# A change to a kernel

A Trainium2 kernel in raw Bass. Each change is traced through the code before it is run; then its result is given, and at the end why.

## The inputs

From the reference program:

~~~python
D_MODEL = 1024
BATCH = 1
SEQ = 512
DEPTH = 2
HEAD_DIM = 64
ATTN_HQ = 8
ATTN_HKV = 2
ATTN_GROUP = ATTN_HQ // ATTN_HKV
WINDOW = 128
ATTN_BLOCK = 128
ROT_DIM = HEAD_DIM // 4
ROPE_THETA = 500000.0
DN_H = 4
DN_DK = 64
DN_DV = 64
DN_CONV = 4
DN_CHUNK = 64
CV_GROUPS = 4
CV_C = CV_GROUPS * HEAD_DIM
CV_K = 31
ATTN_QW = ATTN_HQ * HEAD_DIM
ATTN_KVW = ATTN_HKV * HEAD_DIM
DN_KW = DN_H * DN_DK
DN_VW = DN_H * DN_DV
D_MIX = ATTN_QW + DN_VW + CV_C
IN_SIZES = (ATTN_QW, ATTN_KVW, ATTN_KVW, DN_KW, DN_KW, DN_VW, DN_H, DN_H, DN_VW, 2 * CV_C)
N_IN = ATTN_QW + 2 * ATTN_KVW + 2 * DN_KW + 2 * DN_VW + 2 * DN_H + 2 * CV_C
D_FF = 2816
N_EXPERTS = 8
TOP_K = 2
D_FF_EXPERT = 1024
N_DENSE = (DEPTH + 1) // 2
N_MOE = DEPTH // 2
EPS = 1e-6
kernel_name = 'hymba_style_swa_deltanet_conformer_moe_adaln'
~~~

The reference program's inputs, by name, type and shape:

~~~text
x: float32 [1, 512, 1024]
c: float32 [1, 1024]
positions: int32 [1, 512]
ada_w: float32 [2, 2, 1024, 3072]
ada_b: float32 [2, 2, 3072]
norm_mix_g: float32 [2, 1024]
norm_ffn_g: float32 [2, 1024]
w_in: float32 [2, 1024, 2312]
attn_sinks: float32 [2, 8]
dn_conv_w: float32 [2, 4, 768]
dn_a_log: float32 [2, 4]
dn_dt_bias: float32 [2, 4]
dn_norm_g: float32 [2, 64]
cv_dw_w: float32 [2, 31, 256]
cv_dw_b: float32 [2, 256]
cv_ln_g: float32 [2, 256]
cv_ln_b: float32 [2, 256]
w_out: float32 [2, 1024, 1024]
ffn_w_gate: float32 [1, 1024, 2816]
ffn_w_up: float32 [1, 1024, 2816]
ffn_w_down: float32 [1, 2816, 1024]
router_w: float32 [1, 1024, 8]
router_b: float32 [1, 8]
moe_w_gate: float32 [1, 8, 1024, 1024]
moe_w_up: float32 [1, 8, 1024, 1024]
moe_w_down: float32 [1, 8, 1024, 1024]
final_norm_g: float32 [1024]
~~~

## The kernel

This version passes the check below. Parts that the changes do not touch are left out, as marked.

~~~python
import numpy as np
import concourse.bass as bass
from concourse import mybir
from contextlib import ExitStack
F32 = mybir.dt.float32
F32R = mybir.dt.float32r
I32 = mybir.dt.int32
ALU = mybir.AluOpType
ACT = mybir.ActivationFunctionType
AX = mybir.AxisListType
P = 128
D = 1024
S = 512
DC = D // P
# ... lines 15 to 22 left out
D_FF = 2816
FC = D_FF // P
NE = 8
FE = 1024 // P
N_IN_TILES = 18
EPS = 1e-6
NEG = -1.0e30
Q0, K0, V0, DQ, DK, DV, DZ, CA, CB = 0, 4, 5, 6, 8, 10, 12, 14, 16
C_COLS = {}
_at = 0
# ... lines 33 to 39 stand in the diff
P_COLS = {}
_at = 0
for _n, _w in (("adab", 96), ("ng", 4 * DC), ("fg", DC), ("c", DC), ("wba", DEPTH * DC * 8), ("dtb", DEPTH),
# ... lines 43 to 47 left out
N_PAR = _at
T_IN = [0, 70 + 16]
T_OUT = [18, 70 + 16 + 18]
# ... lines 51 to 64 stand in the diff
        lo, hi = C_COLS[name]
        c[:a.shape[0], lo:hi] = a.reshape(a.shape[0], hi - lo)
    p = np.arange(P)
# ... lines 68 to 90 left out
    put("reset", np.tile((np.arange(S) % 64 != 0) * 1.0, (P, 1)))
# ... lines 92 to 100 left out
    put("invf", np.where(d < ROT, inv[d % (ROT // 2)], 0.0)[:, None])
    put("rotm", (d < ROT)[:, None] * 1.0)
    put("nrotm", (d >= ROT)[:, None] * 1.0)
# ... lines 104 to 111 stand in the diff
            return stack.enter_context(nc.sbuf_tensor(name, [P] + shape, dt))
        sems = {}
        def sem(name):
            if name not in sems:
                sems[name] = ctx.enter_context(nc.semaphore(name))
            return sems[name]
# ... lines 118 to 120 left out
        hhi = sb("hhi", [DC, S], F32R)
        hlo = sb("hlo", [DC, S], F32R)
# ... lines 123 to 125 left out
        mod = sb("mod", [96])
        sclg = sb("sclg", [4, DC])
        small = sb("small", [256])
        cosb = sb("cosb", [S])
        sinb = sb("sinb", [S])
        rstd = sb("rstd", [S])
        with ExitStack() as room:
            scr = sb("scr", [17 * 1024], stack=room)
            proj = sb("proj", [N_IN_TILES, S], stack=room)
# ... lines 135 to 140 left out
        with ExitStack() as room:
            ghi = sb("ghi", [FC, S], F32R, stack=room)
            glo = sb("glo", [FC, S], F32R, stack=room)
# ... lines 144 to 154 stand in the diff
            lo, hi = C_COLS[name]
            return cst[0:rows, lo:hi]
        def PR(name, n=0, w=1, rows=P):
# ... lines 158 to 188 left out
        ROTT = unit(6, 3)[:, 0:5 * S].rearrange("p (c s) -> p c s", c=5)
# ... lines 190 to 195 left out
        def _(sp):
            sp.dma_start(cst[:], consts).then_inc(sem("inputs_in"), 16)
            sp.dma_start(par[:], params).then_inc(sem("inputs_in"), 16)
            sp.dma_start(x[:], xT.rearrange("(c p) s -> p c s", p=P)).then_inc(sem("inputs_in"), 16)
            sp.dma_start(posi[:], pos.partition_broadcast(P)).then_inc(sem("inputs_in"), 16)
            def load_ada(i, j, first=False):
                if not first:
                    sp.wait_ge(sem("ada_acc"), 4 * i + j - 3)
# ... lines 204 to 207 left out
            for j in range(2):
                sp.dma_start(raw[:, j, 0:DC * P], w8[j, :, :]).then_inc(sem(f"tile_in{j}"), 16)
# ... lines 210 to 212 left out
            def load_tile(src, n, slot, g, width):
                sp.wait_ge(sem("lo_ready"), g - 1)
                sp.dma_start(raw[:, slot, 0:width], src[bass.ds(n, 1), :, :].rearrange("a p n -> p (a n)"))\
                    .then_inc(sem(f"tile_in{slot}"), 16)
            with sp.Fori(1, T_DN0 // 2) as i:
                for j in range(2):
                    load_tile(w8, 2 * i + j, j, 2 * i + j, DC * P)
# ... lines 220 to 228 stand in the diff
        @block.gpsimd
# ... lines 230 to 235 stand in the diff
            with pe.Fori(0, 12) as i:
                for j in range(4):
                    pe.wait_ge(sem("ada_acc"), 4 * i + j + 1)
# ... lines 239 to 243 left out
                pe.wait_ge(sem("sq_ready"), s + 1)
# ... lines 245 to 247 left out
            def tile(g, slot, b, rhs_hi, rhs_lo, k0, kn, start, stop):
                pe.wait_ge(sem("lo_ready"), g + 1)
                n = 0
                for k in range(kn):
                    w_hi = whi[:, slot, k * P:(k + 1) * P]
                    w_lo = wlo[:, slot, k * P:(k + 1) * P]
                    for a, r in ((w_hi, rhs_hi), (w_hi, rhs_lo), (w_lo, rhs_hi)):
                        ins = pe.matmul(ps[:, b, :], a, r[:, k0 + k, :], start=(start and n == 0),
                                        stop=(stop and n == 3 * kn - 1))
                        n += 1
                ins.then_inc(sem("tile_done"), 1)
            def pairs(iters, g0, u0, rhs_hi, rhs_lo, base=0, ubase=0, hidden=None):
                with pe.Fori(0, iters) as i:
                    for j in range(2):
                        if hidden is not None and j == 0:
                            pe.wait_ge(sem("glo_ready"), hidden)
                        pe.wait_ge(sem(f"bank_free{j}"), u0 + ubase + i)
                        tile(g0 + base + 2 * i + j, j, j, rhs_hi, rhs_lo, 0, DC, True, True)
            def h_ready(s):
                pe.wait_ge(sem("h_ready"), 8 * s + 8)
            for layer in range(DEPTH):
# ... lines 269 to 391 left out
                for n in range(2):
                    ins = pe.matmul(ps[:, 3, :], C("ones"), proj[:, CB + n, :], start=(n == 0), stop=(n == 1))
                ins.then_inc(sem("cvar_done"), 1)
# ... lines 395 to 402 stand in the diff
                        for j in range(2):
                            pe.wait_ge(sem(f"bank_free{j}"), U_DN0 + i)
                            for half in range(2):
# ... lines 406 to 427 stand in the diff
            count = {}
            def mark(ins, name, n=1):
                count[name] = count.get(name, 0) + n
                ins.then_inc(sem(name), 1)
                act.wait_ge(sem(name), count[name])
            def split(slot, g, use, width=DC * P):
                act.wait_ge(sem(f"tile_in{slot}"), use)
                if not (isinstance(g, int) and g < 2):
                    act.wait_ge(sem("tile_done"), g - 1)
                act.activation(whi[:, slot, 0:width], raw[:, slot, 0:width], ACT.Copy).then_inc(sem("hi_ready"), 1)
# ... lines 438 to 444 stand in the diff
                act.wait_ge(sem("ssum_ready"), s + 1)
                act.activation(rstd[:], ps[:, 2, :], ACT.Sqrt, scale=1.0 / D, bias=C("eps")).then_inc(sem("rms_ready"), 1)
                if s == 4:
                    return
                for k in range(DC):
# ... lines 450 to 456 stand in the diff
            act.activation(sinb[:], ang[:, 2, :], ACT.Sin).then_inc(sem("sincos"), 1)
            act.activation(cosb[:], ang[:, 3, :], ACT.Sin).then_inc(sem("sincos"), 1)
# ... lines 459 to 461 left out
            for layer in range(DEPTH):
                v = layer + 1
                norm(2 * layer)
                g0 = T_IN[layer]
                with act.Fori(0, 9) as i:
                    for j in range(2):
                        split(j, g0 + 2 * i + j + 2, 16 * i + 8 * g0 + 32)
                        act.wait_ge(sem("tile_done"), g0 + 2 * i + j + 1)
                        act.activation(proj[:, bass.ds(2 * i + j, 1), :], ps[:, j:j + 1, :], ACT.Copy)\
                            .then_inc(sem(f"bank_free{j}"), 1)
                for j in range(2):
                    act.wait_ge(sem(f"bank_free{j}"), U_IN[layer] + 9)
                for n in range(4):
# ... lines 475 to 485 left out
                    for a in range(2):
# ... lines 487 to 489 left out
                        act.activation(PT[:, :, lo // P:2, :],
                                       ps[:, 4:6, :].rearrange("p b (c k q) -> p (b c) k q", c=2, k=2)[:, :, lo // P:2, :],
                                       ACT.Copy).then_inc(sem("pt_ready"), 1)
# ... lines 493 to 500 left out
                act.activation(unit(11, 2)[:, 0:1024], ps[:, 2:4, :].rearrange("p b n -> p (b n)"), ACT.Sqrt,
                               scale=64.0, bias=C("eps64"))
                act.activation(unit(11, 2)[:, 1024:2048], ps[:, 4:6, :].rearrange("p b n -> p (b n)"), ACT.Sqrt,
                               bias=C("eps")).then_inc(sem("dn_norm_ready"), 1)
# ... lines 505 to 520 left out
                act.activation(UC, ps[:, 0:2, :].rearrange("p b n -> p (b n)"), ACT.Copy).then_inc(sem("uc_ready"), 1)
# ... lines 522 to 524 left out
                act.activation(unit(10), ps[:, 0:2, :].rearrange("p b n -> p (b n)"), ACT.Sqrt, scale=1.0 / 64,
                               bias=C("eps")).then_inc(sem("orms_ready"), 1)
                act.wait_ge(sem("cxc_ready"), v)
                act.activation(proj[:, CB:CB + 2, :], proj[:, 6:8, :], ACT.Square).then_inc(sem("csq_ready"), 1)
                act.wait_ge(sem("cvar_done"), v)
                act.activation(rstd[:], ps[:, 3, :], ACT.Sqrt, scale=1.0 / 256, bias=C("eps")).then_inc(sem("crms_ready"), 1)
                act.wait_ge(sem("cn_ready"), v)
                for n in range(2):
                    mark(act.activation(proj[:, 6 + n, :], proj[:, 6 + n, :], ACT.Silu,
                                        scale=PR("lng", layer * 2 + n), bias=PR("lnb", layer * 2 + n)), "cy_ready")
                act.wait_ge(sem("yd_ready"), v)
                act.activation(hhi[:], proj[:, 0:8, :], ACT.Copy).then_inc(sem("yhi_ready"), 1)
                g0 = T_OUT[layer]
# ... lines 538 to 541 left out
                def gate_up(g0, k0, u0, off=0, uoff=0):
                    def step(i, j, width):
                        split(j, g0 + off + 2 * i + j + 2, 16 * i + 8 * (g0 + off) + 32, width)
                    def one(i, width):
                        step(i, 0, width)
                        act.wait_ge(sem("tile_done"), g0 + off + 2 * i + 1)
# ... lines 548 to 557 stand in the diff
                    one = gate_up(T_GU0, 0, U_GU0)
                    with act.Fori(0, FC - 1) as i:
                        one(i, DC * P)
                    with act.Fori(FC - 1, FC) as i:
                        one(i, KD * P)
                    with act.Fori(0, 7) as i:
                        for j in range(2):
                            split(j, T_DN0 + 2 * i + j + 2, 16 * i + 8 * T_DN0 + 32, KD * P)
# ... lines 566 to 580 stand in the diff
            count = {}
            here = [0]
            def link(ins):
                here[0] += 1
                ins.then_inc(sem("dve_step"), 1)
                dve.wait_ge(sem("dve_step"), here[0])
            def mark(ins, name):
                count[name] = count.get(name, 0) + 1
                ins.then_inc(sem(name), 1)
                dve.wait_ge(sem(name), count[name])
            def tt(out, a, b, op=ALU.mult):
                return dve.tensor_tensor(out, a, b, op)
            def stt(out, a, s, b, op0=ALU.mult, op1=ALU.add):
                return dve.scalar_tensor_tensor(out=out, in0=a, scalar=s, in1=b, op0=op0, op1=op1)
            def split(slot, g, width=DC * P):
                dve.wait_ge(sem("hi_ready"), g + 1)
                dve.tensor_tensor(wlo[:, slot, 0:width], raw[:, slot, 0:width], whi[:, slot, 0:width].bitcast(F32),
                                  ALU.subtract).then_inc(sem("lo_ready"), 1)
            def norm(s):
                dve.wait_ge(sem("rms_ready"), s + 1)
                link(dve.reciprocal(rstd[:], rstd[:]))
                if s == 4:
                    for k in range(DC):
                        stt(h[:, k, :], x[:, k, :], PR("fg", k), rstd[:], ALU.mult, ALU.mult).then_inc(sem("out_ready"), 1)
# ... lines 605 to 610 stand in the diff
            dve.wait_ge(sem("inputs_in"), 64)
            two_pi = 2 * np.pi
            c1 = 6.28125
            c2 = float(np.float32(np.round((two_pi - c1) * 2 ** 17) / 2 ** 17))
# ... lines 615 to 660 left out
            for layer in range(DEPTH):
                v = layer + 1
                norm(2 * layer)
                g0 = T_IN[layer]
                with dve.Fori(0, 9) as i:
                    for j in range(2):
                        split(j, g0 + 2 * i + j + 2)
# ... lines 668 to 676 stand in the diff
                for n in range(4):
                    lo = P if n == 0 else 0
                    w = 256 - lo
# ... lines 680 to 698 left out
                for n in range(6):
                    o = unit(0, 3)[:, n * S:(n + 1) * S]
                    src = proj[:, DQ + n, :]
                    w = lambda k: PR("dconv", (layer * 6 + n) * 4 + k)
                    link(dve.tensor_scalar(o, src, w(3), None, ALU.mult))
                    for k in (2, 1, 0):
                        d = 3 - k
                        if (n, k) == (5, 0):
                            stt(o[:, d:], src[:, :S - d], w(k), o[:, d:]).then_inc(sem("dconv_done"), 1)
# ... lines 708 to 714 left out
                def taps(m):
                    for _ in range(min(m, len(tap_list))):
                        d, n = tap_list.pop(0)
                        o = proj[:, 6 + n, :]
                        src = proj[:, CA + n, :]
# ... lines 720 to 821 left out
                def residual(n, j, done, gate, uses):
                    dve.wait_ge(sem("tile_done"), done)
                    dve.wait_ge(sem(f"bank_free{j}"), uses)
                    stt(x[:, bass.ds(n, 1), :], ps[:, j:j + 1, :], mod[:, bass.ds(n + gate, 1)], x[:, bass.ds(n, 1), :])\
                        .then_inc(sem(f"bank_free{j}"), 1)
                g0 = T_OUT[layer]
                with dve.Fori(0, 4) as i:
                    for j in range(2):
                        split(j, g0 + 2 * i + j + 2)
                        residual(2 * i + j, j, g0 + 2 * i + j + 1, layer * 48 + 16, U_OUT[layer] + i)
# ... lines 832 to 849 stand in the diff
                if layer == 0:
                    with dve.Fori(0, FC - 1) as i:
# ... lines 852 to 863 left out
                    for j in range(2):
                        dve.wait_ge(sem(f"bank_free{j}"), X_USES[2])
                else:
                    def slot(n):
                        return logit[:, n * 32:(n + 1) * 32].rearrange("p (t e) -> p t e", t=4)
                    def four(n):
                        return small[:, 204 + 4 * n:208 + 4 * n]
                    def wide(ap):
                        return ap.unsqueeze(2).broadcast_to([P, 4, NE])
# ... lines 873 to 875 left out
                    for n, (src, hot) in enumerate(((0, 3), (4, 5))):
# ... lines 877 to 879 left out
                        link(dve.tensor_reduce(four(3), slot(1), AX.X, ALU.max))
                        link(tt(slot(hot), slot(1), wide(four(3)), ALU.is_equal))
# ... lines 882 to 911 stand in the diff
def _tiles(w):
    k, n = w.shape
    return w.reshape(k // P, P, n // P, P).transpose(2, 1, 0, 3).reshape(n // P, P, k)
def kernel(**inputs):
# ... lines 916 to 922 left out
    tiles = []
    for layer in range(DEPTH):
        tiles.append(_tiles(a["w_in"][layer][:, in_cols]))
        tiles.append(_tiles(a["w_out"][layer][out_rows]))
# ... lines 927 to 938 stand in the diff
    params = np.zeros((P, N_PAR), np.float32)
    def put(name, v):
        lo, hi = P_COLS[name]
        params[:v.shape[0], lo:hi] = v.reshape(v.shape[0], hi - lo)
# ... lines 943 to 952 left out
    put("dng", np.tile(a["dn_norm_g"].T, (2, 1)))
    put("cconv", a["cv_dw_w"].reshape(DEPTH, CV_K, 2, P).transpose(3, 0, 2, 1))
    for name, key in (("cb", "cv_dw_b"), ("lng", "cv_ln_g"), ("lnb", "cv_ln_b")):
        put(name, a[key].reshape(DEPTH, 2, P).transpose(2, 0, 1))
    put("rw", a["router_w"][0].reshape(DC, P, NE).transpose(1, 0, 2))
# ... lines 958 to 964 stand in the diff
    args = [nc.dram_tensor(f"in_{k}", v.shape, mybir.dt.from_np(v.dtype), kind="ExternalInput").ap()
            for k, v in arrays.items()]
# ... lines 967 to 970 left out
~~~

## The check

Each version is built for the chip and then run in the instruction-level simulator with its race detector on. The run must end, and the outputs must be finite and agree with the reference within bounds. A version can fail by a data race, a semaphore race, a deadlock, NaN or inf, wrong values, a read of memory that it has not written, or a refusal by the build. The simulator fills memory that was never written with NaN and refuses most reads of bytes that still belong to an earlier tile.

## Change 1, to the kernel above

~~~diff
--- before.py
+++ after.py
@@ -33,7 +33,7 @@
 for _n, _w in (("ident", 128), ("ones", 128), ("bones", 128), ("rot", 128), ("istk", 64), ("amask", 256),
                ("mincT", 64), ("bd", 128), ("lev", 6 * 128), ("lev1c", 64), ("reset", 512),
                ("selb", 256), ("selg", 256), ("invf", 1), ("rotm", 1), ("nrotm", 1),
-               ("eps", 1), ("eps64", 1), ("rank", 8)):
+               ("eps", 1), ("eps64", 1), ("rank", 8), ("before", 128), ("iota", 128), ("part", 1), ("blocks", 16 * 8)):
     C_COLS[_n] = (_at, _at + _w)
     _at += _w
 N_CONST = _at
@@ -51,14 +51,18 @@
 T_GU0 = 26
 T_DN0 = 70
 T_MOE = 70 + 16 + 26
-T_END = T_MOE + NE * 24
+NB = 2 * S // P + NE - 1
+NT = 24
+NUN = NT // 2
+UNITS = [("g", 0, 0), ("g", 0, 4), ("u", 0, 0), ("u", 0, 4), ("g", 1, 0), ("g", 1, 4), ("u", 1, 0), ("u", 1, 4),
+         ("d", 0, 0), ("d", 1, 0), ("d", 0, 4), ("d", 1, 4)]
 KD = FC // 2
 U_IN = [1, 1 + 9 + 4 + 22 + 4]
 U_OUT = [1 + 9, U_IN[1] + 9]
 U_GU0 = U_OUT[0] + 4
 U_DN0 = U_GU0 + 22
 U_MOE = U_OUT[1] + 4
-X_USES = [1, U_GU0, U_IN[1], U_MOE, U_MOE + NE * 12]
+X_USES = [1, U_GU0, U_IN[1], U_MOE]
 def constants():
     c = np.zeros((P, N_CONST), np.float32)
     def put(name, a):
@@ -104,8 +108,12 @@
     put("eps", np.full((P, 1), EPS))
     put("eps64", np.full((P, 1), 64 * EPS))
     put("rank", np.tile(8.0 - np.arange(8), (P, 1)))
+    put("before", (p[:, None] < p[None, :]) * 1.0)
+    put("iota", np.tile(p * 1.0, (P, 1)))
+    put("part", p[:, None] * 1.0)
+    put("blocks", np.tile(np.repeat(np.arange(16.0), 8), (P, 1)))
     return c
-def trunk(nc, xT, consts, params, pos, ada, w8, w11, outT):
+def trunk(nc, xT, consts, params, pos, ada, w8, w11, wm, outT):
     ctx = ExitStack()
     with ctx:
         def sb(name, shape, dt=F32, stack=ctx):
@@ -144,11 +152,28 @@
             sg = sb("sg", [S], stack=room)
             gt = sb("gt", [S], stack=room)
         with ExitStack() as room:
-            sb("experts_hidden", [FE, S], stack=room)
-            comb = sb("comb", [NE, S], stack=room)
-            combt = sb("combt", [S], stack=room)
-            combm = sb("combm", [S], stack=room)
-            logit = sb("logit", [4 * NE * 8], stack=room)
+            rawm = sb("rawm", [3, 4 * S], stack=room)
+            whm = sb("whm", [4, 2 * S], F32R, stack=room)
+            wlm = sb("wlm", [4, 2 * S], F32R, stack=room)
+            xgh = sb("xgh", [DC, P], F32R, stack=room)
+            xgl = sb("xgl", [DC, P], F32R, stack=room)
+            hih = sb("hih", [FE, P], F32R, stack=room)
+            hil = sb("hil", [FE, P], F32R, stack=room)
+            yh = sb("yh", [D], F32R, stack=room)
+            yl = sb("yl", [D], F32R, stack=room)
+            sgm = sb("sgm", [2, S], stack=room)
+            tm = sb("tm", [2, S], stack=room)
+            bc = sb("bc", [4, S], stack=room)
+            G = sb("G", [4, P], F32R, stack=room)
+            SC = sb("SC", [S], F32R, stack=room)
+            junk = sb("junk", [S], stack=room)
+            logit = sb("logit", [8 * 32], stack=room)
+            rt = sb("rt", [96], stack=room)
+            ebi = sb("ebi", [16], I32, stack=room)
+        def rawm_tile(t):
+            return rawm[:, t // 2 % 3, (t % 2) * 1024:(t % 2) * 1024 + 1024]
+        def lo_counts(t):
+            return (t + 1) - (t + 1) // 3, (t + 1) // 3
         h = scr[:, 0:DC * S].rearrange("p (c s) -> p c s", c=DC)
         ps = ctx.enter_context(nc.psum_tensor("ps", [P, 8, 512], F32))
         def C(name, rows=P):
@@ -220,9 +245,32 @@
             with sp.Fori(0, 8) as i:
                 for j in range(2):
                     load_tile(w11, 2 * i + j, j, 2 * i + j + T_DN0, KD * P)
-            with sp.Fori(0, (T_END + 2 - T_DN0 - 16) // 2) as i:
+            with sp.Fori(0, (T_MOE + 2 - T_DN0 - 16) // 2) as i:
                 for j in range(2):
                     load_tile(w8, 2 * i + j + T_DN0, j, 2 * i + j + T_DN0 + 16, DC * P)
+            sp.wait_ge(sem("htok_lo"), 4)
+            def load_unit(b, expert, u, first=False):
+                at = expert * NUN + u
+                if not isinstance(at, int):
+                    at = sp.snap(at, min_val=0, max_val=NE * NUN - 1)
+                if not first:
+                    back, t = (0, 2 * (u - 3) + 1) if u >= 3 else (1, 2 * (u + NUN - 3) + 1)
+                    nd, npool = lo_counts(t)
+                    split = 16 * (b - back) + nd
+                    sp.wait_ge(sem("lom_dve"), split)
+                    sp.wait_ge(sem("lom_pool"), split)
+                sp.dma_start(rawm[:, u % 3, :], wm[bass.ds(at, 1), :, :].rearrange("a p n -> p (a n)"))\
+                    .then_inc(sem(f"unit_in{u % 3}"), 16)
+            sp.wait_ge(sem("eb_ready"), 1)
+            first = sp.value_load(ebi[0:1, 0:1], min_val=0, max_val=NE - 1)
+            for u in range(NUN):
+                load_unit(0, first, u, u < 3)
+            with sp.Fori(1, NB) as b:
+                expert = sp.value_load(ebi[0:1, bass.ds(b, 1)], min_val=0, max_val=NE - 1)
+                for u in range(NUN):
+                    load_unit(b, expert, u)
+            for u in range(2):
+                load_unit(NB, 0, u)
             sp.wait_ge(sem("out_ready"), DC)
             sp.dma_start(outT.rearrange("(c p) s -> p c s", p=P), h).then_inc(sem("stored"), 16)
             sp.wait_ge(sem("stored"), 16)
@@ -230,6 +278,16 @@
         def _(pool):
             for name in ("bank_free0", "bank_free1", "glo_ready"):
                 pool.sem_inc(sem(name), 1)
+            pool.sem_inc(sem("tilem_done"), 4)
+            pool.sem_inc(sem("xm_done"), DC)
+            def low(b, t):
+                pool.wait_ge(sem("him_ready"), NT * b + t + 1)
+                pool.tensor_tensor(wlm[:, t % 4, :], rawm_tile(t), whm[:, t % 4, :].bitcast(F32), ALU.subtract)\
+                    .then_inc(sem("lom_pool"), 2)
+            with pool.Fori(0, NB) as b:
+                for t in range(2, NT, 3):
+                    low(b, t)
+            low(NB, 2)
         @block.tensor
         def _(pe):
             pe.wait_ge(sem("inputs_in"), 64)
@@ -395,8 +453,8 @@
                 pe.wait_ge(sem("ylo_ready"), v)
                 pairs(4, T_OUT[layer], U_OUT[layer], hhi, hlo)
                 squares(2 * layer + 1)
-                h_ready(2 * layer + 1)
                 if layer == 0:
+                    h_ready(1)
                     pairs(FC, T_GU0, U_GU0, hhi, hlo)
                     pe.wait_ge(sem("glo_ready"), 1 + FC)
                     with pe.Fori(0, 4) as i:
@@ -406,22 +464,96 @@
                                 tile(T_DN0 + 4 * i + 2 * j + half, half, j, ghi, glo, half * KD, KD,
                                      half == 0, half == 1)
                 else:
+                    pe.wait_ge(sem("hs_ready"), 4 * DC)
                     for t in range(4):
                         for k in range(DC):
                             ins = pe.matmul(ps[:, 3, t * NE:(t + 1) * NE], h[:, k, t * P:(t + 1) * P],
                                             PR("rw", k * NE, NE), start=(k == 0), stop=(k == DC - 1))
                     ins.then_inc(sem("logits_done"), 1)
-                    pe.wait_ge(sem("combine_ready"), 1)
-                    for t in range(4):
-                        ins = pe.transpose(ps[0:NE, 4, t * P:(t + 1) * P], logit[:, 64 + t * NE:64 + (t + 1) * NE], C("ident"))
-                    ins.then_inc(sem("combt_done"), 1)
-                    for e in range(NE):
-                        pe.wait_ge(sem("combm_ready"), e + 1)
-                        pe.matmul(ps[:, 5, :], C("ones", NE), combm[0:NE, :], start=True, stop=True)\
-                            .then_inc(sem("comb_done"), 1)
-                    with pe.Fori(0, NE) as e:
-                        pairs(FE, T_MOE, U_MOE, hhi, hlo, 24 * e, 12 * e)
-                        pairs(4, T_MOE + 16, U_MOE + 8, ghi, glo, 24 * e, 12 * e, 1 + FC + FE + FE * e)
+                    for c in range(4):
+                        if c >= 2:
+                            pe.wait_ge(sem("htok_lo"), c - 1)
+                        for k in range(DC):
+                            ins = pe.transpose(ps[:, 6 * (c % 2) + k // 4, (k % 4) * P:(k % 4) * P + P],
+                                               h[:, k, c * P:(c + 1) * P], C("ident"))
+                        ins.then_inc(sem("htok_done"), 1)
+                    pe.wait_ge(sem("sel_ready"), 1)
+                    sel = logit[:, 224:256]
+                    for c in range(4):
+                        for c2 in range(c + 1):
+                            pe.matmul(ps[:, 4, c * NE:(c + 1) * NE], C("before") if c2 == c else C("ones"),
+                                      sel[:, c2 * NE:(c2 + 1) * NE], start=(c2 == 0), stop=(c2 == c))
+                    for c in range(4):
+                        ins = pe.matmul(ps[:, 5, 0:NE], C("ones"), sel[:, c * NE:(c + 1) * NE], start=(c == 0), stop=(c == 3))
+                    ins.then_inc(sem("ranks_done"), 1)
+                    for q in range(4):
+                        pe.wait_ge(sem("diag_ready"), q + 1)
+                        if q:
+                            pe.wait_ge(sem("bc_ready"), q)
+                        pe.matmul(ps[:, 2, :], C("ones"), junk[:], start=True, stop=True).then_inc(sem("bc_done"), 1)
+                    def gather(b):
+                        pe.wait_ge(sem("G_ready"), 1 + b)
+                        for half, part in ((0, hhi), (2, hlo)):
+                            tok = part[:].rearrange("p c s -> p (c s)").rearrange("p (c d) -> p c d", c=4)
+                            for k in range(DC):
+                                for c in range(4):
+                                    ins = pe.matmul(ps[:, half + k // 4, (k % 4) * P:(k % 4) * P + P],
+                                                    tok[:, c, k * P:(k + 1) * P], G[:, c, :], start=(c == 0), stop=(c == 3))
+                            ins.then_inc(sem("gather_done"), 1)
+                    def scatter(chunks, b):
+                        for n in chunks:
+                            if n >= 4:
+                                pe.wait_ge(sem("xm_done"), DC * b + DC + n - 3)
+                            pe.matmul(ps[:, 4 + n % 4, :], yh[:, n * P:(n + 1) * P], SC[:], start=True, stop=False)
+                            pe.matmul(ps[:, 4 + n % 4, :], yl[:, n * P:(n + 1) * P], SC[:], start=False, stop=True)\
+                                .then_inc(sem("scatter_done"), 1)
+                    def turn(b, half):
+                        pe.wait_ge(sem("tm_ready"), 2 * b + half + 1)
+                        for q in range(4):
+                            ins = pe.transpose(ps[:, 4 + half, q * P:(q + 1) * P], tm[:, half, q * P:(q + 1) * P], C("ident"))
+                        ins.then_inc(sem("turn_done"), 1)
+                    pe.wait_ge(sem("htok_lo"), 4)
+                    gather(0)
+                    with pe.Fori(0, NB) as b:
+                        for t in range(NT):
+                            what, half, k0 = UNITS[t // 2]
+                            k0 += 2 * (t % 2)
+                            if t == 0:
+                                pe.wait_ge(sem("xgh_ready"), b + 1)
+                                pe.wait_ge(sem("xgl_ready"), b + 1)
+                            if t == 4:
+                                pe.wait_ge(sem("y_ready"), b + 1)
+                                pe.wait_ge(sem("SC_ready"), b + 1)
+                                scatter(range(0, 4), b)
+                            if t == 8:
+                                scatter(range(4, 8), b)
+                            if t == 12:
+                                pe.wait_ge(sem("xm_done"), DC * b + 2 * DC)
+                                turn(b, 0)
+                            if t == 16:
+                                pe.wait_ge(sem("hil_ready"), 2 * b + 1)
+                            if t == 20:
+                                turn(b, 1)
+                                gather(b + 1)
+                                pe.wait_ge(sem("hil_ready"), 2 * b + 2)
+                            nd, npool = lo_counts(t)
+                            if t % 3 == 2:
+                                pe.wait_ge(sem("lom_pool"), 16 * b + 2 * npool)
+                            else:
+                                pe.wait_ge(sem("lom_dve"), 16 * b + nd)
+                            bank = {"g": 2 * half, "u": 2 * half + 1, "d": 6 + half}[what]
+                            ah, al = (hih, hil) if what == "d" else (xgh, xgl)
+                            for q in range(2):
+                                k = k0 + q
+                                w_hi = whm[:, t % 4, q * S:(q + 1) * S]
+                                w_lo = wlm[:, t % 4, q * S:(q + 1) * S]
+                                pe.matmul(ps[:, bank, :], ah[:, k, :], w_hi, start=(k == 0), stop=False)
+                                pe.matmul(ps[:, bank, :], ah[:, k, :], w_lo, start=False, stop=False)
+                                ins = pe.matmul(ps[:, bank, :], al[:, k, :], w_hi, start=False, stop=(k == DC - 1))
+                            ins.then_inc(sem("tilem_done"), 1)
+                    pe.wait_ge(sem("y_ready"), NB + 1)
+                    pe.wait_ge(sem("SC_ready"), NB + 1)
+                    scatter(range(DC), NB)
             squares(4)
         @block.scalar
         def _(act):
@@ -438,7 +570,11 @@
             def use_of(g_half):
                 return 16 * g_half + 16
             def norm(s):
-                if s:
+                if s == 4:
+                    act.wait_ge(sem("xm_done"), DC * (NB + 2))
+                    act.wait_ge(sem("lom_pool"), 16 * NB + 2)
+                    act.wait_ge(sem("lom_dve"), 16 * NB + 3)
+                elif s:
                     for j in range(2):
                         act.wait_ge(sem(f"bank_free{j}"), X_USES[s])
                 act.activation(h, x[:], ACT.Square).then_inc(sem("sq_ready"), 1)
@@ -450,7 +586,8 @@
                     act.wait_ge(sem("hn_ready"), 8 * s + k + 1)
                     mark(act.activation(h[:, k, :], h[:, k, :], ACT.Identity, scale=sclg[:, s, k:k + 1],
                                         bias=mod[:, s * 24 + k:s * 24 + k + 1]), "hs_ready")
-                    act.activation(hhi[:, k, :], h[:, k, :], ACT.Copy).then_inc(sem("hhi_ready"), 1)
+                    if s < 3:
+                        act.activation(hhi[:, k, :], h[:, k, :], ACT.Copy).then_inc(sem("hhi_ready"), 1)
             act.wait_ge(sem("inputs_in"), 64)
             act.activation(cact[:, 0:DC], PR("c", 0, DC), ACT.Silu).then_inc(sem("cact_ready"), 1)
             act.wait_ge(sem("ang_ready"), 2)
@@ -548,10 +685,7 @@
                         act.wait_ge(sem("bank_free1"), u0 + uoff + i)
                         act.activation(sg[:], ps[:, 0, :], ACT.Silu).then_inc(sem("bank_free0"), 1)
                         step(i, 1, width)
-                        if layer == 0:
-                            act.wait_ge(sem("bank_free1"), u0 + uoff + i + 1)
-                        else:
-                            act.wait_ge(sem("gt_ready"), k0 - FC + i + 1)
+                        act.wait_ge(sem("bank_free1"), u0 + uoff + i + 1)
                         act.activation(ghi[:, bass.ds(i, 1), :], gt[:].unsqueeze(1), ACT.Copy).then_inc(sem("ghi_ready"), 1)
                     return one
                 if layer == 0:
@@ -566,15 +700,50 @@
                     for j in range(2):
                         split(j, T_DN0 + 16 + j, 16 * 7 + 8 * T_DN0 + 32)
                 else:
+                    for c in range(4):
+                        act.wait_ge(sem("htok_done"), c + 1)
+                        act.activation(hhi[:, 2 * c:2 * c + 2, :], ps[:, 6 * (c % 2):6 * (c % 2) + 2, :], ACT.Copy)\
+                            .then_inc(sem("htok_hi"), 1)
                     act.wait_ge(sem("route_in"), 1)
                     act.activation(small[:, 212:216], small[:, 212:216], ACT.Exp).then_inc(sem("route_exp"), 1)
-                    with act.Fori(0, NE) as e:
-                        one = gate_up(T_MOE, FC + FE * e, U_MOE, 24 * e, 12 * e)
-                        with act.Fori(0, FE) as i:
-                            one(i, DC * P)
-                        with act.Fori(0, 4) as i:
-                            for j in range(2):
-                                split(j, T_MOE + 16 + 24 * e + 2 * i + j + 2, 16 * i + 8 * (T_MOE + 16 + 24 * e) + 32)
+                    for q in range(4):
+                        act.wait_ge(sem("bc_done"), q + 1)
+                        act.activation(bc[:, q, :], ps[:, 2, :], ACT.Copy).then_inc(sem("bc_ready"), 1)
+                    def high(b, t):
+                        if t % 2 == 0:
+                            act.wait_ge(sem(f"unit_in{t // 2 % 3}"), 64 * b + 16 * (t // 6) + 16)
+                        act.wait_ge(sem("tilem_done"), NT * b + t + 1)
+                        act.activation(whm[:, t % 4, :], rawm_tile(t), ACT.Copy).then_inc(sem("him_ready"), 1)
+                    def tokens(b):
+                        act.wait_ge(sem("gather_done"), 2 * b + 1)
+                        act.activation(xgh[:], ps[:, 0:2, :].rearrange("p b (k s) -> p (b k) s", s=P), ACT.Copy)\
+                            .then_inc(sem("xgh_ready"), 1)
+                    def hidden(b, half):
+                        act.wait_ge(sem("turn_done"), 2 * b + half + 1)
+                        act.activation(hih[:, 4 * half:4 * half + 4, :],
+                                       ps[:, 4 + half, :].rearrange("p (k s) -> p k s", s=P), ACT.Copy)\
+                            .then_inc(sem("hih_ready"), 1)
+                    for t in range(4):
+                        high(0, t)
+                    tokens(0)
+                    with act.Fori(0, NB) as b:
+                        for t in range(NT):
+                            if t + 4 < NT:
+                                high(b, t + 4)
+                            else:
+                                high(b + 1, t + 4 - NT)
+                            if t in (3, 11):
+                                act.activation(sgm[:, t // 8, :], ps[:, 2 * (t // 8), :], ACT.Silu)\
+                                    .then_inc(sem("sgm_ready"), 1)
+                            if t == 11:
+                                hidden(b, 0)
+                            if t == 19:
+                                hidden(b, 1)
+                                tokens(b + 1)
+                            if t == 23:
+                                act.wait_ge(sem("pslot_ready"), b + 1)
+                                act.activation(yh[:], ps[:, 6:8, :].rearrange("p b n -> p (b n)"), ACT.Copy,
+                                               scale=rt[:, 80:81]).then_inc(sem("yh_ready"), 1)
             norm(4)
         @block.vector
         def _(dve):
@@ -605,6 +774,8 @@
                     return
                 for k in range(DC):
                     tt(h[:, k, :], x[:, k, :], rstd[:]).then_inc(sem("hn_ready"), 1)
+                if s == 3:
+                    return
                 for k in range(DC):
                     dve.wait_ge(sem("hhi_ready"), 8 * s + k + 1)
                     tt(hlo[:, k, :], h[:, k, :], hhi[:, k, :].bitcast(F32), ALU.subtract).then_inc(sem("h_ready"), 1)
@@ -668,9 +839,9 @@
                 dve.wait_ge(sem("ba_done"), v)
                 dve.tensor_copy(BA, ps[0:8, 3, :]).then_inc(sem("ba_copied"), 1)
                 dve.wait_ge(sem("rot_done"), v)
-                bc = lambda ap: ap.unsqueeze(1).broadcast_to([P, 5, S])
-                link(tt(ROTT, ps[:, 2:7, :], bc(sinb[:])))
-                link(tt(proj[:, 0:5, :], proj[:, 0:5, :], bc(cosb[:])))
+                five = lambda ap: ap.unsqueeze(1).broadcast_to([P, 5, S])
+                link(tt(ROTT, ps[:, 2:7, :], five(sinb[:])))
+                link(tt(proj[:, 0:5, :], proj[:, 0:5, :], five(cosb[:])))
                 tt(proj[:, 0:5, :], proj[:, 0:5, :], ROTT, ALU.add).then_inc(sem("rope_done"), 1)
                 dve.wait_ge(sem("vt_done"), v)
                 dve.tensor_copy(VTOK, ps[:, 7, :].rearrange("p (n d) -> p n d", n=4)).then_inc(sem("vtok_ready"), 1)
@@ -832,18 +1003,13 @@
                 for j in range(2):
                     dve.wait_ge(sem(f"bank_free{j}"), X_USES[2 * layer + 1])
                 norm(2 * layer + 1)
-                def gate_up(i, g0, k0, u0, width, e=None):
+                def gate_up(i, g0, k0, u0, width):
                     for j in range(2):
                         split(j, g0 + 2 * i + j + 2, width)
                     dve.wait_ge(sem("tile_done"), g0 + 2 * i + 2)
                     dve.wait_ge(sem("bank_free0"), u0 + i + 1)
                     dve.wait_ge(sem("glo_ready"), k0 + i + 1)
-                    if e is None:
-                        tt(gt[:].unsqueeze(1), ps[:, 1:2, :], sg[:].unsqueeze(1)).then_inc(sem("bank_free1"), 1)
-                    else:
-                        tt(gt[:].unsqueeze(1), ps[:, 1:2, :], sg[:].unsqueeze(1)).then_inc(sem("bank_free1"), 1)
-                        dve.wait_ge(sem("bank_free1"), u0 + i + 1)
-                        tt(gt[:].unsqueeze(1), gt[:].unsqueeze(1), comb[:, bass.ds(e, 1), :]).then_inc(sem("gt_ready"), 1)
+                    tt(gt[:].unsqueeze(1), ps[:, 1:2, :], sg[:].unsqueeze(1)).then_inc(sem("bank_free1"), 1)
                     dve.wait_ge(sem("ghi_ready"), k0 + i + 1)
                     tt(glo[:, bass.ds(i, 1), :], gt[:].unsqueeze(1), ghi[:, bass.ds(i, 1), :].bitcast(F32), ALU.subtract)\
                         .then_inc(sem("glo_ready"), 1)
@@ -882,30 +1048,129 @@
                         if n == 0:
                             link(stt(slot(4), slot(3), NEG, slot(0)))
                     mark(tt(four(2), four(1), four(0), ALU.subtract), "route_in")
+                    mark(tt(slot(7), slot(3), slot(5), ALU.add), "sel_ready")
+                    for c in range(4):
+                        dve.wait_ge(sem("htok_hi"), c + 1)
+                        tt(hlo[:, 2 * c:2 * c + 2, :], ps[:, 6 * (c % 2):6 * (c % 2) + 2, :],
+                           hhi[:, 2 * c:2 * c + 2, :].bitcast(F32), ALU.subtract).then_inc(sem("htok_lo"), 1)
+                    dve.wait_ge(sem("ranks_done"), 1)
+                    cnt, nblk, incl, base = (rt[:, 8 * q:8 * q + 8] for q in range(4))
+                    link(dve.tensor_copy(cnt, ps[:, 5, 0:NE]))
+                    link(dve.tensor_scalar(nblk, cnt, 0.0, None, ALU.is_gt))
+                    for q in range(1, 4):
+                        link(stt(nblk, cnt, float(q * P), nblk, ALU.is_gt, ALU.add))
+                    link(dve.tensor_tensor_scan(incl, C("ones")[:, 0:NE], nblk, 0.0, ALU.mult, ALU.add))
+                    link(tt(base, incl, nblk, ALU.subtract))
+                    link(dve.tensor_scalar(base, base, float(P), None, ALU.mult))
+                    link(tt(slot(6), ps[:, 4, 0:32].rearrange("p (t e) -> p t e", t=4),
+                            base.unsqueeze(1).broadcast_to([P, 4, NE]), ALU.add))
+                    for hot, q in ((3, 4), (5, 5)):
+                        link(tt(slot(1), slot(hot), slot(6)))
+                        link(dve.tensor_reduce(four(q), slot(1), AX.X, ALU.add))
+                    eb3 = junk[:, 0:128].rearrange("p (b e) -> p b e", b=16)
+                    link(tt(eb3, incl.unsqueeze(1).broadcast_to([P, 16, NE]),
+                            C("blocks").rearrange("p (b e) -> p b e", b=16), ALU.is_le))
+                    link(dve.tensor_reduce(rt[:, 40:56], eb3, AX.X, ALU.add))
+                    link(dve.tensor_scalar(rt[:, 40:56], rt[:, 40:56], float(NE - 1), None, ALU.min))
+                    mark(dve.tensor_copy(ebi[:], rt[:, 40:56]), "eb_ready")
                     dve.wait_ge(sem("route_exp"), 1)
                     link(dve.tensor_scalar(four(3), four(2), 1.0, None, ALU.add))
                     link(dve.reciprocal(four(3), four(3)))
                     link(tt(four(2), four(2), four(3)))
-                    link(tt(slot(3), slot(3), wide(four(3))))
-                    link(tt(slot(5), slot(5), wide(four(2))))
-                    mark(tt(slot(2), slot(3), slot(5), ALU.add), "combine_ready")
-                    dve.wait_ge(sem("combt_done"), 1)
-                    link(dve.tensor_copy(combt[0:NE, :], ps[0:NE, 4, :]))
-                    for e in range(NE):
-                        mark(dve.tensor_scalar(combm[0:NE, :], combt[0:NE, :], C("ident", NE)[:, e:e + 1], None, ALU.mult),
-                             "combm_ready")
-                        dve.wait_ge(sem("comb_done"), e + 1)
-                        link(dve.tensor_copy(comb[:, e, :], ps[:, 5, :]))
-                    with dve.Fori(0, NE) as e:
-                        with dve.Fori(0, FE) as i:
-                            gate_up(i, T_MOE + 24 * e, FC + FE * e, U_MOE + 12 * e, DC * P, e)
-                        with dve.Fori(0, 4) as i:
-                            for j in range(2):
-                                split(j, T_MOE + 16 + 24 * e + 2 * i + j + 2)
-                                residual(2 * i + j, j, T_MOE + 16 + 24 * e + 2 * i + j + 1, 72 + 16,
-                                         U_MOE + 8 + 12 * e + i)
-                    for j in range(2):
-                        dve.wait_ge(sem(f"bank_free{j}"), X_USES[4])
+                    diag = junk[:].rearrange("p (c j) -> p c j", c=4)
+                    ident3 = C("ident").unsqueeze(1).broadcast_to([P, 4, P])
+                    def along(ap4):
+                        return ap4.unsqueeze(2).broadcast_to([P, 4, P])
+                    for q, src in enumerate((4, 5, 3, 2)):
+                        if q:
+                            dve.wait_ge(sem("bc_done"), q)
+                        mark(tt(diag, ident3, along(four(src))), "diag_ready")
+                    dve.wait_ge(sem("bc_done"), 4)
+                    dve.wait_ge(sem("bc_ready"), 4)
+                    jcol, pslot = rt[:, 56:57], rt[:, 80:81]
+                    link(dve.tensor_copy(jcol, C("part")))
+                    dve.memset(yh[:].bitcast(I32), 0).then_inc(sem("zeroed"), 1)
+                    dve.memset(SC[:].bitcast(I32), 0).then_inc(sem("SC_ready"), 1)
+                    dve.memset(yl[:].bitcast(I32), 0).then_inc(sem("y_ready"), 1)
+                    iota3 = C("iota").unsqueeze(1).broadcast_to([P, 4, P])
+                    j4 = junk[:].rearrange("p (c j) -> p c j", c=4)
+                    PER = 9
+                    local = [0]
+                    def step(ins, b):
+                        local[0] += 1
+                        ins.then_inc(sem("block_step"), 1)
+                        dve.wait_ge(sem("block_step"), PER * b + local[0])
+                    def token_to_slot(link):
+                        link(tt(G[:], along(four(4)), iota3, ALU.is_equal))
+                        link(tt(j4, along(four(5)), iota3, ALU.is_equal))
+                        tt(G[:], G[:].bitcast(F32), j4, ALU.add).then_inc(sem("G_ready"), 1)
+                        link(dve.tensor_scalar(small[:, 220:228], small[:, 220:228], -float(P), None, ALU.add))
+                    def slot_to_token(link):
+                        link(stt(junk[:], bc[:, 0, :], jcol, bc[:, 2, :], ALU.is_equal, ALU.mult))
+                        link(dve.tensor_reduce(rt[:, 81:82], junk[:], AX.X, ALU.add))
+                        link(stt(junk[:], bc[:, 1, :], jcol, bc[:, 3, :], ALU.is_equal, ALU.mult))
+                        link(dve.tensor_reduce(rt[:, 82:83], junk[:], AX.X, ALU.add))
+                        tt(pslot, rt[:, 81:82], rt[:, 82:83], ALU.add).then_inc(sem("pslot_ready"), 1)
+                        link(dve.tensor_scalar(junk[:], bc[:, 0, :], jcol, None, ALU.is_equal))
+                        link(stt(SC[:], bc[:, 1, :], jcol, junk[:], ALU.is_equal, ALU.add))
+                        dve.tensor_scalar(jcol, jcol, float(P), None, ALU.add).then_inc(sem("SC_ready"), 1)
+                    def low(b, t):
+                        if t % 3 != 2:
+                            dve.wait_ge(sem("him_ready"), NT * b + t + 1)
+                            tt(wlm[:, t % 4, :], rawm_tile(t), whm[:, t % 4, :].bitcast(F32), ALU.subtract)\
+                                .then_inc(sem("lom_dve"), 1)
+                    def tokens(b):
+                        dve.wait_ge(sem("gather_done"), 2 * b + 2)
+                        dve.tensor_copy(xgl[:], ps[:, 2:4, :].rearrange("p b (k s) -> p (b k) s", s=P))\
+                            .then_inc(sem("xgl_ready"), 1)
+                    def add(n, b):
+                        dve.wait_ge(sem("scatter_done"), DC * b + n + 1)
+                        dve.wait_ge(sem("xm_done"), DC * b + n + 1)
+                        stt(x[:, n, :], ps[:, 4 + n % 4, :], mod[:, 88 + n:89 + n], x[:, n, :]).then_inc(sem("xm_done"), 1)
+                    def times(b, half):
+                        dve.wait_ge(sem("tilem_done"), NT * b + 8 * half + 12)
+                        dve.wait_ge(sem("sgm_ready"), 2 * b + half + 1)
+                        tt(tm[:, half, :], sgm[:, half, :], ps[:, 2 * half + 1, :]).then_inc(sem("tm_ready"), 1)
+                    def hidden(b, half):
+                        dve.wait_ge(sem("hih_ready"), 2 * b + half + 1)
+                        tt(hil[:, 4 * half:4 * half + 4, :], ps[:, 4 + half, :].rearrange("p (k s) -> p k s", s=P),
+                           hih[:, 4 * half:4 * half + 4, :].bitcast(F32), ALU.subtract).then_inc(sem("hil_ready"), 1)
+                    token_to_slot(link)
+                    for t in range(4):
+                        low(0, t)
+                    tokens(0)
+                    with dve.Fori(0, NB) as b:
+                        for t in range(NT):
+                            if t + 4 < NT:
+                                low(b, t + 4)
+                            else:
+                                low(b + 1, t + 4 - NT)
+                            if t == 3:
+                                for n in range(4):
+                                    add(n, b)
+                            if t == 7:
+                                times(b, 0)
+                                for n in range(4, DC):
+                                    add(n, b)
+                            if t == 9:
+                                slot_to_token(lambda ins: step(ins, b))
+                            if t == 11:
+                                hidden(b, 0)
+                            if t == 13:
+                                token_to_slot(lambda ins: step(ins, b))
+                            if t == 15:
+                                times(b, 1)
+                            if t == 19:
+                                hidden(b, 1)
+                                tokens(b + 1)
+                            if t == 23:
+                                dve.wait_ge(sem("yh_ready"), b + 1)
+                                stt(yl[:], ps[:, 6:8, :].rearrange("p b n -> p (b n)"), pslot, yh[:].bitcast(F32),
+                                    ALU.mult, ALU.subtract).then_inc(sem("y_ready"), 1)
+                    assert local[0] == PER, local
+                    for n in range(DC):
+                        add(n, NB)
+                    dve.wait_ge(sem("xm_done"), DC * (NB + 2))
             norm(4)
 def _chunks(a):
     return a.reshape((-1, P) + a.shape[1:]).swapaxes(0, 1)
@@ -927,12 +1192,11 @@
         if layer == 0:
             g, u = _tiles(a["ffn_w_gate"][0]), _tiles(a["ffn_w_up"][0])
             tiles.append(np.stack([g, u], 1).reshape(-1, P, D))
-    for e in range(NE):
-        g, u = _tiles(a["moe_w_gate"][0, e]), _tiles(a["moe_w_up"][0, e])
-        tiles.append(np.stack([g, u], 1).reshape(-1, P, D))
-        tiles.append(_tiles(a["moe_w_down"][0, e]))
     tiles.append(np.zeros((2, P, D), np.float32))
     w8 = np.concatenate(tiles)
+    which = {"g": a["moe_w_gate"][0], "u": a["moe_w_up"][0], "d": a["moe_w_down"][0]}
+    wm = np.stack([which[m][:, k * P:(k + 4) * P, f * S:(f + 1) * S].reshape(NE, 4, P, S).transpose(0, 2, 1, 3)
+                   for m, f, k in UNITS], 1).reshape(NE * NUN, P, 4 * S)
     wd = _tiles(a["ffn_w_down"][0]).reshape(DC, P, 2, KD * P)
     w11 = wd.transpose(0, 2, 1, 3).reshape(2 * DC, P, KD * P)
     ada = a["ada_w"].reshape(4, DC, P, 12, 256).transpose(0, 3, 2, 1, 4).reshape(48, P, DC * 256)
@@ -958,7 +1222,7 @@
     put("rb", np.broadcast_to(a["router_b"], (P, NE)))
     arrays = {
         "xT": a["x"][0].T, "consts": constants(), "params": params, "pos": a["positions"],
-        "ada": ada, "w8": w8, "w11": w11,
+        "ada": ada, "w8": w8, "w11": w11, "wm": wm,
     }
     nc = _bacc.Bacc("TRN2", target_bir_lowering=False, num_devices=1)
     arrays = {k: np.ascontiguousarray(v) for k, v in arrays.items()}
~~~

### Trace

1. The diff in order.
   - Constants: `before`, `iota`, `part`, `blocks` are added. `T_END` gives way to `NB` = 15, `NT` = 24, `NUN` = 12 and `UNITS`.
   - Fourth room: `rawm`, `whm`, `wlm`, token, hidden, y, `G`, `SC`, `junk`, `rt` and `ebi` replace `comb*`.
   - SP: the `w8` loop is shortened and `load_unit` is added with `unit_in0..2`.
   - Pool: seeds `tilem_done` by 4 and `xm_done` by 8, and subtracts every third tile.
   - PE: token transposes (banks 0,1,6,7), ranks (4,5), broadcasts (2), gather (0-3), turn (4,5), scatter (4-7), expert tiles (0-3,6,7).
   - ACT: `norm` changes for s=3 and s=4; `high`, `tokens`, `hidden` and `yh` are added.
   - DVE: slot positions, block experts, one-hots, `low`, `add`, `times`, `yl`.
   - Host: `wm` replaces the expert tiles of `w8`.

2. `w8` loop. (112+2-70-16)//2 = 14 trips load tiles 70..97. `w8` holds 18+8+44+18+8+2 = 98 tiles. The largest g is 13*2+1+86 = 113, and layer 1's last split is 104+6+1+2 = 113. The counts match.

3. Room aliasing. `h` is the first 16 KiB of `scr`, in the first room, and `rawm` starts the fourth, so the two plausibly overlap. Can a DMA overwrite `h` while PE reads it? SP waits `htok_lo` 4. That follows `htok_done` 4, and the logit matmuls precede those transposes on PE. The Trainium skill says matmuls start and complete in program order, so the reads are over. At the end, `norm(4)` writes `h` after `lom_pool` 16*15+2 and `lom_dve` 16*15+3. The trailing lows are t=0,1,3 on DVE (3) and t=2 on Pool (2), so both are reached, and ACT's own reads come before. The room adds to about 103 KiB, against 104 KiB for `scr` plus `proj` alone; `cst` grows 1.5 KiB. The remaining total stands in omitted lines.

4. Removed waits. `h_ready(3)` and the s=3 `hhi` writes are gone. PE now waits `hs_ready` 4*DC = 32, reached after the eighth mark of s=3. `hhi` is rewritten only after `htok_done`, which follows layer 1's output matmuls on PE.

5. SP waits use `split = 16 * (b - back) + nd` for both semaphores, although Pool's progress is `npool`. Is this too small, or does it hang? Pool adds 2 per tile, 16 per block. Unit 3 has t=1: nd=2, npool=0, so it asks for Pool tile 2, in unit 1. Unit 4: t=3, nd=3, needs Pool tile 5 (value 4), in unit 2. Unit 6: t=7, nd=6, tile 8 in unit 4. Unit 7: t=9, nd=7, tile 11 in unit 5. Next block's unit 0: t=19, nd=14, tile 20; unit 1: nd=15, tile 23 in unit 11. Since nd >= 2*npool the wait is sufficient, and every tile asked for is already loaded. Over-strict, but no cycle.

6. Tile pipeline. `high` waits `tilem_done >= NT*b+t+1`. With the seed of 4, tile t starts once tile t-4 is consumed, so `whm`/`wlm` slot t%4 is free. `unit_in` needs 64*b+16*(t//6)+16: four units per slot per block agree. PE waits 16*b+nd or 16*b+2*npool. The seeds are ordered before the other increments: PE's first tile depends on a `high` that needs the seed, and the first `add` needs `xm_done >= 1`.

7. Block 0 by hand. PE runs tiles 0-3, then scatters n=0..3 from zeroed `yh`, `yl`, `SC` (`y_ready` 1, `SC_ready` 1). DVE at t=3 adds them; each waits `scatter_done`. At t=8 PE's n=4 needs `xm_done` 9 = 8+1. ACT's silu at t=3 follows `high(7)`, hence tiles 0..3. `times(0,0)` needs 12 = 4+8, so tiles 0..7. PE at t=12 needs `xm_done` 16 and `tm_ready` 1, both produced at DVE t=7, whose `low(11)` needs only tile 7. ACT `hidden` at t=11 follows `high(15)`, which needs tile 11; PE then does `turn` before tile 12. At t=20 PE needs `tm_ready` 2 (DVE t=15) and `G_ready` 2 (DVE t=13), then `hil_ready` 2 (DVE t=19, whose `low(23)` needs tile 19). No circular wait appears.

8. PSUM banks. `gather(b+1)` rewrites 0-3 after `tm_ready` 2b+2, which follows both silus and both products. Expert tile 0 waits `xgh_ready` and `xgl_ready`. ACT may read 0,1 while PE writes 2,3: different banks. Turn uses 4,5 after all adds. Down projection uses 6,7; ACT reads them after `high(b+1,3)`, whose value 24(b+1)+4 means every tile of block b is done; DVE reads after `yh_ready`. The next scatter waits `y_ready`. On 6 and 7 the two accumulation groups interleave in separate banks, so neither clears the other's bits.

9. Set-up phase. Transposes c=2,3 wait `htok_lo` 1,2. DVE reaches them after routing without `route_exp`, which ACT performs after its four copies. Bank 2 broadcasts are guarded by `bc_ready`, and `junk` rewrites by `bc_done`. No cycle.

10. DVE read-after-write. `slot_to_token` has six links and `token_to_slot` three: `PER` = 9. `jcol`'s increment has no direct DVE wait; does the next block read stale data? It raises `SC_ready`, PE waits b+1 in the next block, and DVE then waits `scatter_done`; closed. `pslot` is covered through `pslot_ready` and `yh_ready`. `SC` is rewritten at t=9 after all adds at t=7. `G` at t=13 follows the last `gather_done`. The `yh` memset carries `zeroed`, which nothing waits on, but the later `yl` memset raises `y_ready`, and the Trainium skill gives VectorE as strict FIFO.

11. Values. `before[p',p]` gives exclusive ranks, earlier chunks add `ones`, and `base` is 128 times the exclusive block sum. Blocks number at most 8+7 = 15 = `NB`. Spare blocks clamp to expert 7 and have empty one-hots. `four(4)`, `four(5)` are columns 220..227, exactly those shifted by -128. The `wm` layout [expert, unit, p, 4*S] matches `rawm_tile` with k0 += 2*(t%2). Gate columns 88+n equal the old 72+16+n. Block b's output is scattered in b+1, and the last after the loop; the final `xm_done` is 8+8*16 = 136 = DC*(NB+2).

12. Operands. Pool touches SBUF only. Each DVE instruction has at most one PSUM tensor, and matmul outputs stay within one bank. `ebi` is read on SP after `eb_ready`.

13. Weighing. No fault is found. The riskiest new access is the reuse of `rawm` under the single `split` count; nd >= 2*npool together with `sem("lom_pool"), split` closes it. What remains open is the space total and the register use of the snaps. The forecast is a pass.

Verdict before the run: it passes the check (chance of passing: 79 in 100).

### Result

The version passed the check.

## Why change 1 passed

A near version failed with a data race:

~~~text
RaceCondition: Single-core race (core 0)
WRITE(scr) without proper synchronization with prior op READ(rawm) which is Pool instruction #140, but this WRITE is only synchronized with Pool instructions through #139.
Prior Instruction I-517 :  PL TensorTensor out=[dt.float32r@wlm_set+2048:[[4096, 128], [1, 1024]]] in=[dt.float32@rawm_set+2048:[[6144, 128], [1, 1024]], dt.float32@whm_set+2048:[[4096, 128], [1, 1024]]] op=AluOpType.subtract  update:S[lom_pool]+=2
Current Instruction I-3590 : ACT Activation wait:S[xm_done]>=136 out=[dt.float32@scr_set:[[17408, 128], [1, 4096]]] in=[dt.float32@x_set:[[4096, 128], [1, 4096]], 0, 1, 0] func=ActivationFunctionType.Square  update:S[sq_ready]++1
~~~

From that version to this one:

~~~diff
--- before.py
+++ after.py
@@ -573,4 +573,6 @@
                 if s == 4:
                     act.wait_ge(sem("xm_done"), DC * (NB + 2))
+                    act.wait_ge(sem("lom_pool"), 16 * NB + 2)
+                    act.wait_ge(sem("lom_dve"), 16 * NB + 3)
                 elif s:
                     for j in range(2):
~~~

The weakest place is the end of the block loop. `rawm` sits in the fourth room and shares bytes with `scr`, and `h` is `scr[:, 0:DC * S]`. After the loop Pool runs `low(NB, 2)`, which reads `rawm_tile(2)`, and DVE has run `low(NB, t)` for t = 0, 1, 3. Nothing consumes these four tiles: no matmul, scatter or `add` follows from them. So `xm_done` at `DC * (NB + 2)` = 136 proves that every addition to `x` is over and says nothing about Pool's last subtract.

The near version's `norm(4)` had only the `xm_done` wait. Its message names exactly this pair: Pool's `TensorTensor` I-517 reading `rawm` with `update:S[lom_pool]+=2`, and ACT's `Square` I-3590 writing `scr` behind `wait:S[xm_done]>=136`, ordered only through the Pool instruction before.

Here `act.wait_ge(sem("lom_pool"), 16 * NB + 2)` closes it. Each of 15 blocks gives 8 Pool tiles times 2, or 240, and the last one makes 242, the value waited for. `lom_dve` reaches 16 * 15 + 3 = 243 in the same way. The rule, from the message, is that a write needs proper synchronization with each earlier reader of the same bytes; here that is a wait. ACT's own trailing `high` reads are covered too, since the subtracts that these waits count themselves wait for `him_ready`.

On a chip. No chip run of this version is shown, and a pass in the simulator leaves that open.

The trace in hindsight. The forecast was right. Step 3 decided it: it asked about `h` over `rawm` and recounted both waits in `norm(4)`. Step 13 nevertheless ranks `rawm` reuse under `split` as riskiest, while the near run shows the end of the loop was.

Step 9 says "ACT performs after its four copies"; that order is right. Step 3's "about 103 KiB" recounts to 24+16+16+4+4+4+4+4+4+4+4+8+2+2+2+1 KiB plus 448 bytes, 103.4 KiB, so it holds.

One detail of step 7 is false, without effect on the forecast: it gives DVE's t=7 and t=19 a `low(11)` and a `low(23)` that need tiles 7 and 19, but 11 and 23 leave 2 modulo 3, so DVE's `low` does nothing there and Pool subtracts both tiles. The space total and the overlap rested on left-out lines; the build's acceptance settles the space, and the message, naming `scr` against `rawm`, settles the overlap.

To carry over. When a loop prefetches past its last trip into a buffer that shares bytes with another, check that what the next writer of those bytes waits for covers the trailing reads themselves, since a semaphore on the final results may not cover work that nothing consumes.
